# Two-layer trunk with indexed sparse attention, gated convolution and gated recurrence

A Trainium2 kernel in Tile, and a series of changes to it. Each change is traced through the code, then its result is given.

The kernel walks the step list `EVEN`: `stripe` streams weights from DRAM, splits them into two float16 parts and accumulates three products per tile on `P`, while `S` and `V` evacuate the PSUM banks. Each `stripe` advances `clock[0]` by its matmul time, and side work (`dots`, `select`, `keys_values`, the attention blocks, the layer norm) is queued with `at` and traced in time order by `catch_up`. SBUF and PSUM tiles come from pools whose tags hold a fixed number of slots, so the order of tracing fixes the order in which tiles of a tag take those slots. Data dependences between tiles are tracked automatically, and `issue_after` adds queue order on one engine. A second list, `later`, holds copying and accumulating DMAs on `G` that build the `esum` weight sums in DRAM, a few per `send`.

## The inputs

The reference program's inputs, by name, type and shape:

~~~text
x: float32 [1, 512, 2048]
meta_tokens: float32 [16, 2048]
norm_gain: float32 [2, 2048]
final_norm_gain: float32 [2048]
rel_bias_table: float32 [32, 8]
w_in_even: float32 [1, 2048, 6480]
conv_w: float32 [1, 31, 1024]
conv_b: float32 [1, 1024]
conv_ln_gain: float32 [1, 1024]
conv_ln_bias: float32 [1, 1024]
kv_norm_gain: float32 [1, 256]
w_uk: float32 [1, 8, 256, 128]
w_uv: float32 [1, 8, 256, 128]
w_out_even: float32 [1, 2048, 2048]
w_in_odd: float32 [1, 2048, 8192]
lb_logits: float32 [2, 2048]
rec_norm_gain: float32 [1, 2048]
w_out_odd: float32 [1, 2048, 2048]
~~~

## The kernel

This version passes the check below. Parts that the changes do not touch are left out, as marked.

~~~python
import math
from contextlib import ExitStack
import numpy as np
import concourse.bass as bass
import concourse.bass_isa as bass_isa
import concourse.tile as tile
from concourse import mybir
from concourse._compat import with_exitstack
F32 = mybir.dt.float32
F32R = mybir.dt.float32r
F16 = mybir.dt.float16
U8 = mybir.dt.uint8
I32 = mybir.dt.int32
BF16 = mybir.dt.bfloat16
AF = mybir.ActivationFunctionType
OP = mybir.AluOpType
AX = mybir.AxisListType.X
SEQ = 512
NM = 16
T = SEQ + NM
HT = T // 2
D = 2048
KT = D // 128
HB = 8
NB = 4
TOPK = 128
CW = 31
NEG = -1e30
TAKEN = -3e38
BIG = 3e38
EPS = 1e-6
LN_EPS = 1e-5
BL = 1056
BOFF = 527
LEVELS = (1, 2, 4, 8, 16, 32, 64)
KS, QS = 2.0 ** 14, 1.0
EROLE = {"gt": "em", "gb": "em", "qh": "em", "rstd": "em", "u": "em",
         "z": "ec", "acc": "ec", "sq": "ec",
         "Kh": "ek", "Vt": "ek",
         "kih": "ei", "kil": "ei", "wiT": "ei", "ki": "ei", "rt": "ei", "m8": "ei",
         "mask0": "ei", "mask1": "ei", "mask2": "ei", "mask3": "ei"}
EVEN = "g0 s0 g1 s1 g2 s2 g3 s3 s4 s5 s6 s7 k0 k1 k2 k3 h0 h1 h2 g4 g5 h3 g6 h4 g7 h5 n0 h6 h7".split()
STAGE = ([([128, T], "z", 8)] * 8 + [([128, T], "Kh", 3)] * 3 + [([128, 5, 128], "Vt", 3)] * 3
         + [([128, T], "L", 5)] * 2)
V_G0, V_G1, V_GF = 0, 16, 32
V_CW = 48
V_CB = V_CW + 8 * CW
V_LG = V_CB + 8
V_LB = V_LG + 8
V_KV = V_LB + 8
V_LL0 = V_KV + 2
V_LL1 = V_LL0 + 16
V_RG = V_LL1 + 16
NV = V_RG + 16
S_KW, S_QI, S_C, S_GLU, S_GQ, S_GA = 0, 3, 1, 11, 27, 43
S_OE = 51
S_FQV = 67
S_G = S_FQV + 48
S_OO = S_G + 16
NS = S_OO + 16
@with_exitstack
def trunk_kernel(ctx: ExitStack, tc: tile.TileContext, x: bass.AP, w: bass.AP, wukv: bass.AP,
# ... lines 63 to 65 left out
    V, S, G, P, Q = nc.vector, nc.scalar, nc.gpsimd, nc.tensor, nc.sync
    def band(level):
        return tc.high_priority(level * 1000000)
    WGT, EVAC, SIDE, CONV = 5, 4, 3, 2
    consts = ctx.enter_context(tc.tile_pool(name="consts", bufs=1, side="left"))
    wpool = ctx.enter_context(tc.tile_pool(name="wpool", bufs=3, side="left"))
    main_ps = ctx.enter_context(tc.tile_pool(name="main_ps", bufs=3, space=bass.MemoryType.PSUM))
    side_ps = ctx.enter_context(tc.tile_pool(name="side_ps", bufs=3, space=bass.MemoryType.PSUM))
    dram = ctx.enter_context(tc.tile_pool(name="dram", bufs=1, space=bass.MemoryType.DRAM))
    def cst(shape, dt, name):
        return consts.tile(shape, dt, name=name, bufs=1)
    def ps1():
        return side_ps.tile([128, 512], F32, name="s1", bufs=4)
    def pso():
        return side_ps.tile([128, 512], F32, name="po", bufs=1)
# ... lines 81 to 89 left out
    def ones_of(val, name):
        t = cst([128, 128], F32, name)
        V.memset(t, val)
        return t
# ... lines 94 to 104 left out
    warm_in = wpool.tile([128, 1024], F16, name="wl", bufs=5)[:, :512]
    V.memset(warm_in, 1.0)
    warm = main_ps.tile([128, 512], F32, name="mps", bufs=3)
    for n in [512] * 10 + [264, 264, 512] * 6:
        P.matmul(warm[:, :n], warm_in[:, :128], warm_in[:, :n], start=True, stop=True)
    bandc.__exit__(None, None, None)
    def col(c):
        return vec[:, c:c + 1]
    EXP = float(2 ** 23)
    queued = {}
    def all_sum(out, src, op=None):
        queued["G"] = G.partition_all_reduce(out, src, channels=128, reduce_op=op or bass_isa.ReduceOp.add)
    def half_exponent(u, total):
        V.tensor_scalar(u, total.bitcast(I32), 24, 23, op0=OP.logical_shift_right, op1=OP.logical_shift_left)
    def scale_from(total, name, pool=consts):
        u = pool.tile([128, 1], I32, name=name + "u", bufs=1)
        half_exponent(u, total)
        sc = pool.tile([128, 1], I32, name=name + "s", bufs=1)
        V.tensor_scalar(sc, u, -1.0, 204 * EXP, op0=OP.mult, op1=OP.add)
        back = pool.tile([128, 1], F32, name=name + "b", bufs=1)
# ... lines 125 to 128 left out
    with band(WGT + 1):
        for i, (at, n) in enumerate(((V_G0, 16), (V_G1, 16), (V_LG, 8), (V_LB, 8), (V_KV, 2), (V_RG, 16))):
            V.tensor_reduce(vabs[:, i:i + 1], vec[:, at:at + n], axis=AX, op=OP.max, apply_absolute_value=True)
        V.memset(vabs[:, 6:], 0.0)
        all_sum(vmax, vabs, bass_isa.ReduceOp.absmax)
# ... lines 134 to 137 left out
        gains = cst([128, 2, 16], F32, "gains")
        for i, at in enumerate((V_G0, V_G1)):
            V.tensor_scalar(gains[:, i, :], vec[:, at:at + 16], xscale[i][0], None, op0=OP.mult)
    stat = cst([128, 3, 16], F32, "stat")
    with band(WGT + 1):
        V.memset(stat, 0.0)
    with band(CONV):
        V.tensor_scalar(vec[:, V_CW:V_CB], vec[:, V_CW:V_CB], 0.5, None, op0=OP.mult)
    def load_raw(s, pieces=1):
        w32 = wpool.tile([128, 2048], F32, name="w32", bufs=3)
        n = 2048 // pieces
        for i in range(pieces):
            queued["Q"] = Q.dma_start(w32[:, i * n:(i + 1) * n], w[s, :, i * n:(i + 1) * n])
        return w32
    def square_sum(src, ss):
        junk = wpool.tile([128, 2048], BF16, name="junk", bufs=1)
        S.activation(junk[:, :src.shape[-1]], src, AF.Square, accum_out=ss)
    def scales(total, back):
        u = wpool.tile([128, 1], I32, name="u", bufs=4)
        half_exponent(u, total)
        sc = wpool.tile([128, 1], I32, name="sc", bufs=4)
        V.tensor_scalar(sc, u, -1.0, 204 * EXP, op0=OP.mult, op1=OP.add)
        inv = wpool.tile([128, 1], I32, name="inv", bufs=4)
        V.tensor_scalar(inv, u, back, None, op0=OP.add)
        return sc.bitcast(F32), inv.bitcast(F32)
    def split_weights(src, sc):
        hi = wpool.tile([128, 1024], F16, name="wh", bufs=5)
        lo = wpool.tile([128, 1024], F16, name="wl", bufs=5)
        queued["S"] = S.activation(hi, src, AF.Identity, scale=sc)
        V.scalar_tensor_tensor(lo, src, sc, hi, op0=OP.mult, op1=OP.subtract)
        return hi, lo
    def behind(name):
        return tc.issue_after(queued[name].ins) if name in queued else ExitStack()
    def load(s, back, keep=None, known=None):
        w32 = load_raw(s)
        if known is None:
            ss = wpool.tile([128, 1], F32, name="ss", bufs=4)
            with behind("S"):
                square_sum(w32, ss)
            total = wpool.tile([128, 1], F32, name="tot", bufs=4) if keep is None else keep
# ... lines 178 to 182 left out
    flow, clock, tasks = [], [0.0], []
    def at(us, job):
        tasks.append((us, len(tasks), job))
    def catch_up(last=False):
        tasks.sort(key=lambda v: v[:2])
        while tasks and (last or tasks[0][0] < clock[0]):
            us, _, job = tasks.pop(0)
            after = next((i for t, i in flow if t >= us), None)
            with tc.issue_after(after.ins) if after is not None else ExitStack():
                job()
            tasks.sort(key=lambda v: v[:2])
    def bank():
        return main_ps.tile([128, 512], F32, name="mps", bufs=3)
    def columns(wide):
        return (slice(0, HT), slice(HT, T)) if wide else (slice(NM, T),)
    def stripe(s, X, back, wide=True, order=(0, 1), ring=None, keep=None, known=None):
        catch_up()
        cols = columns(wide)
        ring = [r or bank for r in ring or (None, None)]
        parts = [(r(), sl) for r, sl in zip(ring, cols)]
        parts = [(p[:, :sl.stop - sl.start], sl) for p, sl in parts]
        with band(WGT):
            hi, lo, inv = load(s, back, keep, known)
        for n, half in enumerate(order):
            for o, sl in parts:
                for k in range(8):
                    kt = half * 8 + k
                    xh, xl = X[kt]
                    ws = slice(k * 128, k * 128 + 128)
                    if xh.shape[-1] == SEQ:
                        sl = slice(0, SEQ)
                    P.matmul(o, hi[half][:, ws], xh[:, sl], start=n == 0 and k == 0, stop=False)
                    P.matmul(o, hi[half][:, ws], xl[:, sl], start=False, stop=False)
                    mm = P.matmul(o, lo[half][:, ws], xh[:, sl], start=False, stop=n == 1 and k == 7)
                    clock[0] += 3 * o.shape[-1] / 2350
                    flow.append((clock[0], mm))
        return parts, inv
# ... lines 220 to 236 left out
    def put(dst, parts, inv):
        o = T - dst.shape[-1]
        for p, sl in parts:
            S.activation(dst[:, sl.start - o:sl.stop - o], p[:dst.shape[0]], AF.Identity, scale=inv)
    def evac(dst, parts, rstd):
        o = T - dst.shape[-1]
        for p, sl in parts:
            V.tensor_tensor(dst[:, sl.start - o:sl.stop - o], p[:dst.shape[0]], rstd[:dst.shape[0], sl],
                            op=OP.mult)
    def split_rounded(pool, src):
        xh = pool.tile([128, T], F32R, name="ch", bufs=2)
        xl = pool.tile([128, T], F32R, name="cl", bufs=2)
        S.activation(xh, src, AF.Identity)
        V.tensor_tensor(xl, src, xh.bitcast(F32), op=OP.subtract)
        return xh, xl
    def split(pair, src, scale):
        xh, xl = pair[:, 0, :], pair[:, 1, :]
        S.activation(xh, src, AF.Identity, scale=scale)
        V.scalar_tensor_tensor(xl, src, scale, xh, op0=OP.mult, op1=OP.subtract)
        return xh, xl
    def mean_bcast(ones, src, tmp, n=T, ring=(None, None)):
        pieces = []
        step = HT if n == T else n
        for o in range(0, n, step):
            p = (ring[len(pieces)] or ps1)()
            for j, s in enumerate(src):
                P.matmul(p[:, :step], ones, s[:, o:o + step], start=j == 0, stop=j == len(src) - 1)
            pieces.append((p[:, :step], slice(o, o + step)))
        return pieces
    def rstd_from(pieces, dst, eps, tmp=None):
        for p, sl in pieces:
            S.activation(dst[:, sl], p, AF.Ln, bias=eps)
            done = S.activation(dst[:, sl], dst[:, sl], AF.Exp, scale=-0.5)
            if tmp is not None:
                t = tmp[:, sl]
                S.activation(t, dst[:, sl], AF.Square)
                V.scalar_tensor_tensor(t, p, eps, t, op0=OP.add, op1=OP.mult)
                S.activation(t, t, AF.Identity, scale=-0.5, bias=c15)
                V.tensor_tensor(dst[:, sl], dst[:, sl], t, op=OP.mult)
        return done
    bdram = dram.tile([HB, 16, BL], F32, name="bdram")
    mbd = dram.tile([HB, 128, T], F32, name="mbd")
    h1d = dram.tile([KT, 128, T], F32, name="h1d")
    osum = [[dram.tile([128, 1024], F32, name=f"os{p}{i}") for i in range(4)] for p in range(7)]
    esum = [[dram.tile([128, 1024], F32, name=f"es{p}{i}") for i in range(4)] for p in range(8)]
    def sum_steps(sa, sb, d, first=0):
        k1, k2 = slice(first, first + 1024), slice(1024 - first, 2048 - first)
        a1, a2, b1, b2 = w[sa, :, k1], w[sa, :, k2], w[sb, :, k1], w[sb, :, k2]
        return [[(d[0], b1, 0), (d[2], a1, 0)], [(d[0], b2, 1), (d[2], b1, 1)], [(d[1], d[0], 0)],
                [(d[1], a1, 1)], [(d[3], d[1], 0)], [(d[3], a2, 1)]]
    def waves(first, sums, at=0):
        steps = [sum_steps(first + 2 * p, first + 2 * p + 1, d, at) for p, d in enumerate(sums)]
        return [t for h in range(len(sums) + 5) for p in range(len(sums)) if 0 <= h - p < 6 for t in steps[p][h - p]]
    def send(todo, n, name="G"):
        with band(CONV), behind(name):
            for _ in range(min(n, len(todo))):
                dst, src, add = todo.pop(0)
                G.dma_start(dst, src, accum_op=OP.add if add else OP.bypass)
    xp = ctx.enter_context(tc.tile_pool(name="xp", bufs=KT, side="left"))
    r1 = tc.tile_pool(name="r1", bufs=2, side="left")
    E = r1.__enter__()
    ev = ExitStack()
    epools = {"es": E, "ek": E}
    def et(shape, dt, name, bufs):
        return epools[EROLE.get(name, "es")].tile(shape, dt, name=name, bufs=bufs)
    for role in ("ec", "ei", "em"):
        epools[role] = ev.enter_context(tc.tile_pool(name=role, bufs=2, side="right"))
    def wide(dt=F32):
        return E.tile([128, 2 * T], dt, name="pa", bufs=4)
# ... lines 306 to 308 left out
    with band(WGT + 1):
        for k in range(KT):
# ... lines 311 to 318 left out
            if k in (3, 10):
                wc.append(load_raw(S_C + k // 10))
            xin.append(hin)
    sums = []
    with band(EVAC):
        for k in range(KT):
            if k in {0:("acc",2),6:("acc",2),11:("L",5)}:
                acc0 = et([128, T], F32, *{0:("acc",2),6:("acc",2),11:("L",5)}[k])
                sums.append(acc0)
                S.activation(acc0, xin[k], AF.Square)
            else:
# ... lines 330 to 333 left out
    with band(EVAC):
        queued["S"] = rstd_from(mean_bcast(ones_d, sums, None, ring=(pso, ps1)), rstd0, eps_r)
    with band(WGT):
        for k in range(KT):
            t = et([128, T], F32, "sq", 3)
            V.tensor_tensor(t, xin[k], rstd0, op=OP.mult)
            X0.append(split(xp.tile([128, 2, T], F16, name="x", bufs=KT), t, gains[:, 0, k:k + 1]))
    def bias_rows(h, q0, nq, s0, ns):
        return bass.AP(tensor=bdram.tensor,
                       offset=bdram.offset + h * 16 * BL + s0 - q0 + BOFF,
                       ap=[[BL - 8, nq // 8], [-1, 8], [1, ns]])
    def wk(t):
        return NM + 128 * (t + 1)
    kw = et([128, T], F32, "qh", 2)
# ... lines 348 to 352 left out
    with band(SIDE):
        p = ps1()
        with behind("P"):
          for t in range(NB):
            P.transpose(p[:, t * NM:(t + 1) * NM], kw[64:80, NM + 128 * t:NM + 128 * (t + 1)],
# ... lines 358 to 362 left out
        kih = epools["ei"].tile([128, T], F32R, name="kih", bufs=1)
        kil = epools["ei"].tile([128, T], F32R, name="kil", bufs=1)
# ... lines 365 to 372 left out
    for j in range(2):
# ... lines 374 to 376 left out
        with band(SIDE):
            sq = et([128, T], F32, "sq", 3)
            S.activation(sq, c, AF.Square)
        cn.append(c)
        csq.append(sq)
    with band(SIDE):
        mf = et([128, T], F32, "z", 8)
# ... lines 384 to 397 left out
    CX = []
    with band(SIDE):
        rc = et([128, T], F32, "acc", 2)
        rstd_from(mean_bcast(ones_c, csq, None), rc, eps_r, et([128, T], F32, "sq", 3))
        for j in range(2):
            V.scalar_tensor_tensor(cn[j], cn[j], col(V_KV + j), rc, op0=OP.mult, op1=OP.mult)
            CX.append(split_rounded(E, cn[j]))
    blocks = [(0, NM)] + [(NM + 128 * b, 128) for b in range(NB)]
    def keys_values(pr):
        with band(WGT):
            w32 = wpool.tile([128, 2048], F32, name="w32", bufs=3)[:, :1024]
            Q.dma_start(w32, wukv[pr])
            hi = E.tile([128, 1024], F32R, name="uh", bufs=1)
            lo = E.tile([128, 1024], F32R, name="ul", bufs=1)
            S.activation(hi, w32, AF.Copy)
            V.tensor_tensor(lo, w32, hi.bitcast(F32), op=OP.subtract)
            ss = wpool.tile([128, 1], F32, name="ss", bufs=4)
            square_sum(w32[:, 512:], ss)
            all_sum(stat[:, 2, pr:pr + 1], ss)
        Ks = []
        for hh in range(2):
            Kh = et([128, T], F32, "Kh", 3)
            for half in range(2):
                sl = slice(half * HT, half * HT + HT)
                p = ps1()
                n = 0
                for k in range(2):
                    ws = slice((2 * hh + k) * 128, (2 * hh + k + 1) * 128)
                    for a, b in ((hi, 0), (hi, 1), (lo, 0)):
                        P.matmul(p[:, :HT], a[:, ws], CX[k][b][:, sl], start=n == 0, stop=n == 5)
                        n += 1
                S.activation(Kh[:, sl], p[:, :HT], AF.Copy, scale=128.0 ** -0.5)
            Ks.append(Kh)
        Vs = [et([128, 5, 128], F32, "Vt", 3) for _ in range(2)]
        for Vh in Vs:
            G.memset(Vh[:, 0, :], 0.0)
        for i, (s0, ns) in enumerate(blocks):
            p = ps1()
            n = 0
            for k in range(2):
                ws = slice(512 + k * 256, 512 + (k + 1) * 256)
                for a, b in ((hi, 0), (hi, 1), (lo, 0)):
                    P.matmul(p[:ns, :256], CX[k][b][:, s0:s0 + ns], a[:, ws], start=n == 0, stop=n == 5)
                    n += 1
            for hh in range(2):
                S.activation(Vs[hh][:ns, i, :], p[:ns, hh * 128:(hh + 1) * 128], AF.Copy)
        return Ks, Vs
    M = []
    for t in range(NB):
        m = et([128, wk(t)], F32, f"mask{t}", 1)
        with band(SIDE):
            G.memset(m, 0.0)
            G.memset(m[:64, wk(t) - 64:], NEG)
        M.append(m)
    def scores(j):
        ps, inv = stripe(S_QI + j, X0, back0, wide=False)
        catch_up()
        send(later, 2)
        qab = E.tile([128, 2 * SEQ], F32R, name=("uh", "ul")[j % 2], bufs=1)
        qa, qb = qab[:, :SEQ], qab[:, SEQ:]
        ql = wide(F32R)[:, :SEQ]
        lo, up = slice(0, 64), slice(64, 128)
        with band(EVAC):
            for q, hi, lw, hf, other in ((qa, qa, ql, lo, up), (qb, ql, qb, up, lo)):
                S.activation(hi[hf], ps[0][0][hf], AF.Identity, scale=inv[hf])
                V.scalar_tensor_tensor(lw[hf], ps[0][0][hf], inv[hf], hi[hf].bitcast(F32),
                                       op0=OP.mult, op1=OP.subtract)
                G.dma_start(q[other], ql[hf])
        def dots(t, hh):
            h, W = 2 * j + hh, wk(t)
            q = (qa, qb)[hh]
            qs = slice(128 * t, 128 * (t + 1))
            with band(SIDE):
                for s0, s1 in (((0, W),) if W <= 512 else ((0, HT), (HT, W))):
                    p = ps1()
                    se = max(s1, s0 + 256)
                    P.matmul(p[:, :se - s0], q[:, qs], kih[:, s0:se], start=True, stop=False)
                    P.matmul(p[:, :se - s0], q[:, qs], kil[:, s0:se], start=False, stop=True)
                    r = et([128, T], F32, "sq", 3)
                    S.activation(r[:, :s1 - s0], p[:, :s1 - s0], AF.Relu)
                    V.scalar_tensor_tensor(M[t][:, s0:s1], r[:, :s1 - s0], wiT[:, t, h:h + 1],
                                           M[t][:, s0:s1], op0=OP.mult, op1=OP.add)
        for t in range(NB):
            for hh in range(2):
                at(clock[0] + 7.0 + 1.2 * (2 * t + hh), lambda t=t, hh=hh: dots(t, hh))
    def select(t):
        with band(SIDE):
            for _ in range(TOPK // 8):
                m8 = et([128, 8], F32, "m8", 2)
                V.max(m8, M[t])
                V.match_replace(M[t], m8, M[t], TAKEN)
            V.tensor_scalar(M[t], M[t], -2e38, NEG, op0=OP.is_gt, op1=OP.mult)
            V.memset(M[t][:64, wk(t) - 64:], NEG)
    def select_later(t):
        at(clock[0] + 9.0 + 2.4 * t, lambda: select(t))
    Z = []
    def glu(i):
        ps, inv = stripe(S_GLU + 2 * i, X0, half0)
        g = et([128, T], F32, "gt", 3)
        with band(EVAC):
            for p, sl in ps:
                S.activation(g[:, sl], p, AF.Tanh, scale=inv)
        aside(i > 3)
        ps, inv = stripe(S_GLU + 2 * i + 1, X0, back0)
        aside(i > 3)
        v = et([128, T], F32, "gt", 3)
        u = et([128, CW - 1 + T], F32, "u", 2)
        with band(EVAC):
            put(v, ps, inv)
            V.memset(u[:, :CW - 1], 0.0)
            V.scalar_tensor_tensor(u[:, CW - 1:], g, 1.0, v, op0=OP.add, op1=OP.mult)
        z = et([128, T], F32, "z", 8)
        eng = V
        with band(CONV):
            eng.tensor_scalar(z, u[:, :T], col(V_CW + i * CW), col(V_CB + i), op0=OP.mult, op1=OP.add)
            for j in range(1, CW):
                eng.scalar_tensor_tensor(z, u[:, j:j + T], col(V_CW + i * CW + j), z,
                                         op0=OP.mult, op1=OP.add)
        Z.append(z)
    def gate(s, name, keep=None, known=None):
        ps, inv = stripe(s, X0, back0, keep=keep, known=known)
        catch_up()
        dst = et([128, T], F32, name, 2)
        a = et([128, T], F32, "gt", 3)
        with band(EVAC):
            put(a, ps, inv)
            S.activation(dst, a, AF.Tanh, scale=0.5)
            V.scalar_tensor_tensor(dst, dst, 1.0, a, op0=OP.add, op1=OP.mult)
        return dst
    MB = []
    def attend(h, qh, gb, Kh, Vt):
        state = {}
        base = clock[0]
        def softmax(t, nq, q0, W):
            e = et([128, T], F32, "L", 5)
            queued[f"B{h}"] = G.dma_start(e[:nq, :W], bias_rows(h, q0, nq, 0, W))
            if t < NB:
                queued["B"] = G.dma_start(e[:, :W], M[t], accum_op=OP.add)
                if h >= 6:
                    send(later, 1, "B")
            L = e
            st = et([128, 4], F32, "st", 3)
            parts = ((0, W),) if W <= 512 else ((0, HT), (HT, W))
            for i, (s0, s1) in enumerate(parts):
                p = ps1()
                P.matmul(p[:nq, :s1 - s0], qh[:, q0:q0 + nq], Kh[:, s0:s1], start=True, stop=True)
                V.tensor_tensor_reduce(L[:nq, s0:s1], p[:nq, :s1 - s0], e[:nq, s0:s1], -1.0,
                                       st[:nq, i - 1:i] if i else BIG, OP.add, OP.min,
                                       st[:nq, i:i + 1])
# ... lines 547 to 552 left out
        def rows(t):
            with band(SIDE):
                if t == NB:
                    state[t] = softmax(t, NM, 0, NM)
                else:
                    state[t] = softmax(t, 128, NM + 128 * t, wk(t))
        def turn(t):
            L = state[t]
            with band(SIDE):
                pt = et([128, 5, 128], F32, "pt", 2)
                p = ps1()
                if t == NB:
                    P.transpose(p[:NM, :NM], L[:NM, :NM], ident[:NM, :NM])
                    V.tensor_copy(pt[:NM, 0, :NM], p[:NM, :NM])
                else:
                    for j in range(t + 1):
                        P.transpose(p[:, j * 128:(j + 1) * 128], L[:, NM + 128 * j:NM + 128 * (j + 1)], ident)
                    S.activation(pt[:, 1:t + 2, :], p[:, :128 * (t + 1)], AF.Copy)
                    p = ps1()
                    P.transpose(p[:, :128], L[:, :128], ident)
                    S.activation(pt[:, 0, :], p[:, :128], AF.Copy)
            state[t] = pt
        def values(t):
            pt = state[t]
            with band(SIDE):
                if t < NB:
                    if t == 0:
                        state["o"] = pso()
                    for j in range(t + 2):
                        P.matmul(state["o"][:, 128 * t:128 * (t + 1)], Vt[:, j, :], pt[:, j, :],
                                 start=j == 0, stop=j == t + 1)
                    if t == NB - 1:
                        mb = state["mb"] = et([128, T], F32, "L", 5)
                        V.tensor_tensor(mb[:, NM:], state["o"], gb[:, NM:], op=OP.mult)
                    return
                mb = state["mb"]
                p = ps1()
                P.matmul(p[:, :NM], Vt[:NM, 0, :], pt[:NM, 0, :NM], start=True, stop=True)
                V.tensor_tensor(mb[:, :NM], p[:, :NM], gb[:, :NM], op=OP.mult)
                if h < 7:
                    Q.dma_start(mbd[h], mb)
                else:
                    MB.append(mb)
        for t in range(NB + 1):
            start = base + 3.0 + 3.6 * t
            at(start, lambda t=t: rows(t))
            at(start + 5.5, lambda t=t: turn(t))
            at(start + 8.5, lambda t=t: values(t))
    def head(h):
        def both():
            with band(SIDE):
                kv.append(keys_values(h // 2))
        if h % 2 == 0:
            at(clock[0] + (10.0 if h else 17.5), both)
        gb = gate(S_GQ + 2 * h, "gb", stat[:, 1, h:h + 1])
        aside(True)
        ps, inv = stripe(S_GQ + 2 * h + 1, X0, back0)
        catch_up()
        aside(True)
        qh = et([128, T], F32, "qh", 2)
        with band(EVAC):
            put(qh, ps, inv)
        attend(h, qh, gb, kv[-1][0][h % 2], kv[-1][1][h % 2])
    kv = []
    gas = cst([128, 24], F32, "gas")
    gaq = cst([128, 4, 10], I32, "gaq")
    gasum = gaq[:, 3, :].bitcast(F32)
    seen = []
    left = [(S_GA + i, n) for i in range(8) for n in range(2)] + [(S_OE + i, n) for i in range(4) for n in range(2)]
    def foreseen(sl, src):
        with band(EVAC):
            V.tensor_reduce(gasum[:, sl], src, axis=AX, op=OP.add)
            all_sum(gasum[:, sl], gasum[:, sl])
            half_exponent(gaq[:, 0, sl], gasum[:, sl])
            V.tensor_scalar(gaq[:, 1, sl], gaq[:, 0, sl], -1.0, 204 * EXP, op0=OP.mult, op1=OP.add)
    def foresee():
        with band(CONV), behind("S"):
            while seen:
                square_sum(*seen.pop(0))
            if left:
                s, n = left.pop(0)
                raw = wide()[:, :1024]
                S.dma_start(raw, w[s, :, 1024 * n:1024 * (n + 1)])
                seen.append((raw, gas[:, 23 - len(left):24 - len(left)]))
        if len(left) == 7:
            foreseen(slice(0, 8), gas[:, :16].rearrange("p (a b) -> p a b", b=2))
            V.tensor_scalar(gaq[:, 2, :8], gaq[:, 0, :8], back0, None, op0=OP.add)
    def aside(late):
        send(later, 1 if late else 2)
        if late:
            foresee()
    rz = None
    def layer_norm():
        def mean():
            with band(CONV):
                zs = et([128, T], F32, "acc", 2)
                V.tensor_tensor(zs, Z[0], Z[1], op=OP.add)
                for i in range(2, 8):
                    V.tensor_tensor(zs, zs, Z[i], op=OP.add)
                mu = et([128, T], F32, "acc", 2)
                for p, sl in mean_bcast(ones_a, [zs], None):
                    S.activation(mu[:, sl], p, AF.Copy)
                vs_ = et([128, T], F32, "acc", 2)
                for i in range(8):
                    V.tensor_tensor(Z[i], Z[i], mu, op=OP.subtract)
                    if i == 0:
                        S.activation(vs_, Z[i], AF.Square)
                    else:
                        sq = et([128, T], F32, "sq", 3)
                        S.activation(sq, Z[i], AF.Square)
                        V.tensor_tensor(vs_, vs_, sq, op=OP.add)
            return vs_
        def spread(vs_):
            nonlocal rz
            with band(CONV):
                rz = et([128, T], F32, "acc", 2)
                rstd_from(mean_bcast(ones_a, [vs_], None), rz, eps_l)
        kept = []
        at(clock[0] + 18.0, lambda: kept.append(mean()))
        at(clock[0] + 38.0, lambda: spread(kept[0]))
    def mix_scale():
        with band(SIDE):
            sums = cst([128, 8], F32, "mxb")
            for i in range(3):
                V.tensor_reduce(sums[:, i:i + 1], stat[:, i, :], axis=AX, op=OP.add)
            c = [sums[:, i:i + 1] for i in range(8)]
            sq = [vmax[:, i:i + 1] for i in range(6)]
            V.tensor_scalar(c[3], sq[2], 2048.0, None, op0=OP.mult)
            V.scalar_tensor_tensor(c[3], sq[3], 2.0, c[3], op0=OP.mult, op1=OP.add)
            V.tensor_tensor(c[3], c[3], c[0], op=OP.mult)
            V.scalar_tensor_tensor(c[4], c[2], 256.0, sq[4], op0=OP.mult, op1=OP.mult)
            V.tensor_tensor(c[4], c[4], c[1], op=OP.mult)
            V.tensor_tensor(c[3], c[3], c[4], op=OP.add)
            V.scalar_tensor_tensor(c[5], c[3], 16 * 2049.0, sq[0], op0=OP.mult, op1=OP.mult)
            mscale, mback = scale_from(c[5], "mx")
            V.tensor_scalar(c[6], mscale, 0.25, None, op0=OP.mult)
            V.tensor_scalar(c[7], mscale, 0.5, None, op0=OP.mult)
        return c[6], c[7], mback
    later = waves(S_OE, esum, 1024)
    for step in EVEN:
        what, i = step[0], int(step[1:])
        if what == "n":
# ... lines 695 to 703 left out
    XA = [None] * 8
    PA, PB, PC, PD = ([None] * 8 for _ in range(4))
    def stage(i):
        if i == 7:
            XA[i] = MB[0]
            return
        shape, dt, name, bufs = (([128, CW - 1 + T], F32, "u", 2), ([128, T], F32R, "kih", 1),
                                 ([128, T], F32R, "kil", 1))[(0, 0, 1, 2, 0, 0, 1)[i]]
        XA[i] = et(shape, dt, name, bufs)[:, :T].bitcast(F32)
        with band(SIDE), behind("B6" if i < 4 else "B7"):
            G.dma_start(XA[i], mbd[i])
    whole, parts = [], []
    def form(half=False):
        if half:
            return parts.pop(0)
        if not whole:
            return xp.tile([128, 2, T], F16, name="x", bufs=KT)
        return whole.pop(0)()
    def slot(name, shape, bufs, dt=F32):
        def get():
            t = et(shape, dt, name, bufs)
            if len(shape) > 2:
                t = t.rearrange("p a b -> p (a b)")
            return t[:, :T].bitcast(F16).rearrange("p (a b) -> p a b", a=2)
        return get
    def attention_form(i):
        x = XA[i]
        with band(SIDE):
            V.tensor_tensor(x[:, t2], x[:, t1], x[:, t2], op=OP.subtract)
            if i % 2 == 0:
                pairs_of.append(wide().bitcast(F16).rearrange("p (c a b) -> p c a b", c=2, a=2))
            PA[i] = split(pairs_of[-1][:, i % 2], x, mxq[1])
    def mixed_forms(i):
        x, z = XA[i], MA[i]
        with band(SIDE):
            PB[i] = split(form(), z, mxq[0])
            V.scalar_tensor_tensor(z[:, t2], x[:, t2], 2.0, z[:, t2], op0=OP.mult, op1=OP.add)
            V.scalar_tensor_tensor(x[:, t1], x[:, t1], 2.0, z[:, t2], op0=OP.mult, op1=OP.subtract)
            V.tensor_tensor(z[:, t1], z[:, t1], z[:, t2], op=OP.subtract)
            PC[i] = split(form(), z, mxq[0])
            if not parts:
                last = xp.tile([128, 2, T], F16, name="x", bufs=KT).rearrange("p a b -> p (a b)")
                parts.extend(last[:, c * T:(c + 1) * T].rearrange("p (a b) -> p a b", a=2) for c in range(2))
            PD[i] = split(form(True), x[:, t1], mxq[0])
    pairs_of = []
    whole.extend(slot(n, [128, T], 2, F32R) for n in ("ch", "ch", "cl", "cl"))
    KV = [slot("Kh", [128, T], 3), slot("Vt", [128, 5, 128], 3)]
    whole.extend(KV * 2)
    whole.extend([slot("L", [128, T], 5)] * 4 + [slot("pt", [128, 5, 128], 2)] * 2 + KV)
    for name in ("uh", "ul"):
        u = E.tile([128, 1024], F32R, name=name, bufs=1).bitcast(F16)
        parts.extend(u[:, c * T:(c + 1) * T].rearrange("p (a b) -> p a b", a=2) for c in range(3))
    MA = []
    for i in range(8):
        ga = gate(S_GA + i, "qh", known=(gasc[:, i:i + 1], gainv[:, i:i + 1]))
        for n in ((0, 1, 2, 3), (4,), (5,), (), (), (), (6,), (7,))[i]:
            stage(n)
        if i < 6:
            attention_form(i)
        with band(SIDE):
            z = Z[i]
            V.tensor_tensor(z, z, rz, op=OP.mult)
            S.activation(z, z, AF.Identity, scale=col(V_LG + i), bias=col(V_LB + i))
            th = et([128, T], F32, "gt", 3)
            S.activation(th, z, AF.Tanh, scale=0.5)
            V.scalar_tensor_tensor(z, th, 1.0, z, op0=OP.add, op1=OP.mult)
            V.tensor_tensor(z, z, ga, op=OP.mult)
        MA.append(z)
        if i >= 6:
            attention_form(i)
        mixed_forms(i)
    catch_up(True)
    ev.close()
    r2 = tc.tile_pool(name="r2", bufs=1, side="right", reuse_waits="tile")
    r2p = r2.__enter__()
    up = tc.tile_pool(name="up", bufs=2, side="right", reuse_waits="tile")
    U = up.__enter__()
    rstd1 = r2p.tile([128, T], F32, name="rstd1", bufs=1)
    back1 = xscale[1][1]
    gss = r2p.tile([128, 16, 2], F32, name="gss", bufs=1)
    gstat = r2p.tile([128, 16], F32, name="gstat", bufs=1)
    oss = r2p.tile([128, 16, 2], F32, name="oss", bufs=1)
    raws = []
    def early_load(s):
        for o in (0, 1024):
            raw = ht([128, 1024], F32, "gw", 2)
            S.dma_start(raw, w[s, :, o:o + 1024])
            raws.append(raw)
    H1 = []
    HIN = []
    def residual0(name="h1", bufs=12):
        hin = U.tile([128, T], F32, name=name, bufs=bufs)
        G.dma_start(hin, x[len(HIN)])
        HIN.append(hin)
    with band(EVAC), behind("B7"):
        residual0("h0", 2)
        residual0("h0", 2)
        acc1 = U.tile([128, T], F32, name="acc1", bufs=1)
        U.tile([128, 1024], F32, name="w4", bufs=4)
        U.tile([128, T], F32, name="sq1", bufs=2)
        residual0("h2", 2)
        residual0("h2", 2)
    spare = []
    def half_load(src):
        if not spare:
            t = wpool.tile([128, 2048], F32, name="w32", bufs=3)
            spare.extend((t[:, 1024:], t[:, :1024]))
        t = spare.pop()
        Q.dma_start(t, src)
        return t
# ... lines 814 to 821 left out
    def cut(X, sl):
        return [(xh[:, sl], xl[:, sl]) for xh, xl in X]
    def add(dst, p, scale):
        V.scalar_tensor_tensor(dst, p, scale, dst, op0=OP.mult, op1=OP.add)
    def first_square(n):
# ... lines 827 to 829 left out
        else:
            sq = U.tile([128, T], F32, name="sq1", bufs=2)
# ... lines 832 to 834 left out
    def fourth(src):
        t = U.tile([128, 1024], F32, name="w4", bufs=4)
        Q.dma_start(t, src)
        return t
    def pair_begin(p):
        w11, w12, w22 = w[S_OE + 2 * p, :, 1024:], w[S_OE + 2 * p, :, :1024], w[S_OE + 2 * p + 1, :, :1024]
        with band(WGT):
            w11, s1 = half_load(w11), half_load(esum[p][0])
            ninv = wpool.tile([128, 1], F32, name="ninv", bufs=4)
            if p < 2:
# ... lines 845 to 848 left out
            else:
                w12, w22 = fourth(w12), fourth(w22)
                ss = wpool.tile([128, 4], F32, name="ss4", bufs=2)
                with behind("S"):
                    for i, v in enumerate((w11, s1, w12, w22)):
                        square_sum(v, ss[:, i:i + 1])
                one = wpool.tile([128, 2], F32, name="ss", bufs=4)
# ... lines 856 to 858 left out
            V.tensor_scalar(ninv, inv, -1.0, None, op0=OP.mult)
            return (w11, s1, w12, w22), (sc, inv, ninv)
    def pair_corner(p, raw, scale, ring):
        sc, inv, ninv = scale
        with band(WGT):
            w11, s1 = split_weights(raw[0], sc), split_weights(raw[1], sc)
        with band(EVAC), behind("G"):
            while len(HIN) < min(KT, 2 * p + 4):
                residual0()
# ... lines 868 to 870 left out
        with band(EVAC):
            c1 = U.tile([128, T], F32, name="sq1", bufs=2)[:, :HT]
# ... lines 873 to 875 left out
            V.tensor_tensor(hb2, hb2, c1[:, None, :].to_broadcast([128, 2, HT]), op=OP.subtract)
        product(c, s1, y1)
        with band(EVAC):
            add(hb[:, t2], c, ninv)
        return a, b, c
    def pair_rest(p, raw, scale, banks, following):
# ... lines 882 to 885 left out
        with band(WGT):
            vs = [half_load(v) if p < 2 or i in (0, 2, 3) else v
                  for i, v in enumerate((d[1], raw[2], d[2], d[3], raw[3]))]
            s2, w12, s3 = [split_weights(v, sc) for v in vs[:3]]
        nxt = pair_begin(following) if following < 8 else None
        with band(WGT):
            s4, w22 = [split_weights(v, sc) for v in vs[3:]]
        for bank_, wt, xs, first, dst, scl in ((b, s2, u2, True, ha[:, t2], ninv), (a, w12, x21, False, ha[:, t1], inv),
                                               (b, s3, z3, False, hb[:, t2], inv), (c, s4, x22, False, ha[:, t2], inv),
                                               (b, w22, z4, False, hb[:, t1], inv)):
            product(bank_, wt, xs, start=first)
# ... lines 897 to 927 left out
    with band(WGT):
        for n in range(KT):
            t = U.tile([128, 1024], F32, name="w4", bufs=4)[:, :T]
            V.tensor_tensor(t, H1[n], rstd1, op=OP.mult)
            X1.append(split(xp.tile([128, 2, T], F16, name="x", bufs=KT), t, gains[:, 1, n:n + 1]))
    up.__exit__(None, None, None)
    r1.__exit__(None, None, None)
    hp = ctx.enter_context(tc.tile_pool(name="hp", bufs=2, side="left", reuse_waits="tile"))
    def ht(shape, dt, name, bufs=1):
        return hp.tile(shape, dt, name=name, bufs=bufs)
# ... lines 938 to 963 left out
    ON = []
    nlev = [0]
    def halves(ap, m):
        v = ap.rearrange("p (n a m) -> p n a m", a=2, m=m)
        return v[:, :, 0, :], v[:, :, 1, :]
    def split16(hi, lo, src, scale):
        S.activation(hi, src, AF.Copy, scale=scale)
        V.scalar_tensor_tensor(lo, src, scale, hi, op0=OP.mult, op1=OP.subtract)
    def pairs(out, kh, kl, qh, ql):
        P.matmul(out, kh, qh, start=True, stop=False)
        P.matmul(out, kh, ql, start=False, stop=False)
        return P.matmul(out, kl, qh, start=False, stop=True)
    def rec_head(h, fz, q, v):
# ... lines 977 to 1004 left out
        A = ht([128, NB, 128], F32, "A", 2)
        kb, fb = k[:, NM:], f[:, NM:]
        def parts(slot, m, kall, q0):
            kh, kl, qh, ql = cur
            sel = (lambda t: t) if kall else (lambda t: halves(t, m)[0])
            split16(sel(kh[:, slot, :]), sel(kl[:, slot, :]), sel(kb), KS)
            split16(*[t[:, slot, :].rearrange("p (n m) -> p n m", m=m) for t in (qh, ql)], q0, QS)
# ... lines 1012 to 1118 left out
    HS = SEQ // 2
    MO = [None] * 16
    FA = [None] * 8
    FB = [None] * 8
    SLOTS = ["kt0h", "kt0l", "kt1h", "kt1l", "sh", "sl"] + [n for n in ("vt", "kk", "A", "f", "k") for _ in range(2)]
    SHAPE = {"vt": [128, 5, 128], "kk": [128, 4, 128], "A": [128, 4, 128], "f": [128, T], "k": [128, T],
# ... lines 1125 to 1215 left out
    def residual(n):
        H2[n] = xp.tile([128, SEQ], F32, name="x", bufs=KT)
        G.dma_start(H2[n], h1d[n, :, NM:])
    def pair_weights(p):
        sa, sb, d = S_OO + 2 * p, S_OO + 2 * p + 1, osum[p]
        with band(WGT):
            return [split_weights(half_load(v), osc[:, p:p + 1])
                    for v in (w[sa, :, :1024], d[0], d[1], w[sa, :, 1024:], d[2], d[3], w[sb, :, 1024:])]
# ... lines 1224 to 1264 left out
    with band(WGT):
        for n in (KT - 2, KT - 1):
            residual(n)
        W = {n: load(S_OO + n, oback, known=(osc[:, 7:8], oinv[:, 7:8])) for n in (KT - 2, KT - 1)}
    for c in range(2):
# ... lines 1270 to 1290 left out
        with band(EVAC if c else SIDE):
            at = 0
            for g, size in enumerate((4, 4, 4, 2, 2) if c else (2,) * 8):
                if c == 0:
                    o = ht([128, T], F32, "ta" if g % 2 else "fz", 2)
                elif g < 3:
                    o = wpool.tile([128, 2048], F32, name="w32", bufs=3)
                else:
                    o = wpool.tile([128, 1024], F16, name=("wh", "wl")[g - 3], bufs=5).bitcast(F32)
# ... lines 1300 to 1305 left out
def _bucket(d):
    n = np.abs(d)
    b = np.minimum(n, 8)
    for lim in (12, 16, 23, 32, 46, 64, 91):
        b = b + (n >= lim)
    return b + 16 * (d > 0)
# ... lines 1312 to 1344 left out
    def cols(v):
        return np.asarray(v).reshape(-1, 128).T
# ... lines 1347 to 1363 left out
_ORDER = ["x", "w", "wukv", "vecs", "relt", "onehot", "ident", "lmask"]
def kernel(**inputs):
# ... lines 1366 to 1371 left out
    for name in _ORDER:
        arrays[f"in_{name}_dram"] = lay[name]
        args.append(nc.dram_tensor(f"in_{name}_dram", lay[name].shape,
                                   mybir.dt.from_np(lay[name].dtype), kind="ExternalInput").ap())
    args.append(nc.dram_tensor("out_0_dram", (KT, 128, SEQ), F32, kind="ExternalOutput").ap())
# ... lines 1377 to 1382 left out
~~~

## The check

Each version is built for the chip and then run in the instruction-level simulator with its race detector on. The run must end, and the outputs must be finite and agree with the reference within bounds. A version can fail by a data race (a PSUM bank conflict among them), a semaphore race, a deadlock, NaN or inf, wrong values, a read of memory that it has not written, or a refusal by the build. The simulator fills memory that was never written with NaN and refuses most reads of bytes that still belong to an earlier tile. Tile gives a tile its slot at its first write; tiles of one tag take their slots in the order in which the code first writes them, while other ready work may be reordered; a deadlock over slots is found when the kernel is built.

## Change 1, to the kernel above

~~~diff
--- before.py
+++ after.py
@@ -39,7 +39,7 @@
          "Kh": "ek", "Vt": "ek",
          "kih": "ei", "kil": "ei", "wiT": "ei", "ki": "ei", "rt": "ei", "m8": "ei",
          "mask0": "ei", "mask1": "ei", "mask2": "ei", "mask3": "ei"}
-EVEN = "g0 s0 g1 s1 g2 s2 g3 s3 s4 s5 s6 s7 k0 k1 k2 k3 h0 h1 h2 g4 g5 h3 g6 h4 g7 h5 n0 h6 h7".split()
+EVEN = "g0 s0 g1 s1 g2 s2 s3 s4 s5 s6 s7 k0 k1 k2 k3 g3 g4 h0 h1 h2 g5 h3 g6 h4 g7 h5 n0 h6 h7".split()
 STAGE = ([([128, T], "z", 8)] * 8 + [([128, T], "Kh", 3)] * 3 + [([128, 5, 128], "Vt", 3)] * 3
          + [([128, T], "L", 5)] * 2)
 V_G0, V_G1, V_GF = 0, 16, 32
@@ -487,7 +487,7 @@
                 V.max(m8, M[t])
                 V.match_replace(M[t], m8, M[t], TAKEN)
             V.tensor_scalar(M[t], M[t], -2e38, NEG, op0=OP.is_gt, op1=OP.mult)
-            V.memset(M[t][:64, wk(t) - 64:], NEG)
+            queued["K"] = V.memset(M[t][:64, wk(t) - 64:], NEG)
     def select_later(t):
         at(clock[0] + 9.0 + 2.4 * t, lambda: select(t))
     Z = []
@@ -497,9 +497,9 @@
         with band(EVAC):
             for p, sl in ps:
                 S.activation(g[:, sl], p, AF.Tanh, scale=inv)
-        aside(i > 3)
+        aside(i > 2)
         ps, inv = stripe(S_GLU + 2 * i + 1, X0, back0)
-        aside(i > 3)
+        aside(i > 2)
         v = et([128, T], F32, "gt", 3)
         u = et([128, CW - 1 + T], F32, "u", 2)
         with band(EVAC):
@@ -507,12 +507,11 @@
             V.memset(u[:, :CW - 1], 0.0)
             V.scalar_tensor_tensor(u[:, CW - 1:], g, 1.0, v, op0=OP.add, op1=OP.mult)
         z = et([128, T], F32, "z", 8)
-        eng = V
-        with band(CONV):
-            eng.tensor_scalar(z, u[:, :T], col(V_CW + i * CW), col(V_CB + i), op0=OP.mult, op1=OP.add)
+        catch_up()
+        with band(CONV), behind("K"):
+            V.tensor_scalar(z, u[:, :T], col(V_CW + i * CW), col(V_CB + i), op0=OP.mult, op1=OP.add)
             for j in range(1, CW):
-                eng.scalar_tensor_tensor(z, u[:, j:j + T], col(V_CW + i * CW + j), z,
-                                         op0=OP.mult, op1=OP.add)
+                V.scalar_tensor_tensor(z, u[:, j:j + T], col(V_CW + i * CW + j), z, op0=OP.mult, op1=OP.add)
         Z.append(z)
     def gate(s, name, keep=None, known=None):
         ps, inv = stripe(s, X0, back0, keep=keep, known=known)
@@ -594,16 +593,16 @@
                 else:
                     MB.append(mb)
         for t in range(NB + 1):
-            start = base + 3.0 + 3.6 * t
+            start = base + ((3.0, 8.0, 13.0, 20.0, 22.0)[t] if h == 0 else 3.0 + 3.6 * t)
             at(start, lambda t=t: rows(t))
-            at(start + 5.5, lambda t=t: turn(t))
+            at(start + 6.0, lambda t=t: turn(t))
             at(start + 8.5, lambda t=t: values(t))
     def head(h):
         def both():
             with band(SIDE):
                 kv.append(keys_values(h // 2))
         if h % 2 == 0:
-            at(clock[0] + (10.0 if h else 17.5), both)
+            at(clock[0] + 10.0, both)
         gb = gate(S_GQ + 2 * h, "gb", stat[:, 1, h:h + 1])
         aside(True)
         ps, inv = stripe(S_GQ + 2 * h + 1, X0, back0)
@@ -668,8 +667,8 @@
                 rz = et([128, T], F32, "acc", 2)
                 rstd_from(mean_bcast(ones_a, [vs_], None), rz, eps_l)
         kept = []
-        at(clock[0] + 18.0, lambda: kept.append(mean()))
-        at(clock[0] + 38.0, lambda: spread(kept[0]))
+        at(clock[0] + 14.0, lambda: kept.append(mean()))
+        at(clock[0] + 32.0, lambda: spread(kept[0]))
     def mix_scale():
         with band(SIDE):
             sums = cst([128, 8], F32, "mxb")
@@ -756,6 +755,7 @@
     MA = []
     for i in range(8):
         ga = gate(S_GA + i, "qh", known=(gasc[:, i:i + 1], gainv[:, i:i + 1]))
+        send(later, 1)
         for n in ((0, 1, 2, 3), (4,), (5,), (), (), (), (6,), (7,))[i]:
             stage(n)
         if i < 6:
~~~

The change moves `g3` and `g4` to just behind the selections, retimes deferred tasks, starts `foresee` at `g3`, puts convolutions behind `queued["K"]`, and adds a `send` per `S_GA` gate stripe. Two things are to be checked: whether every step in `later` is issued before the `esum` tiles are read, and whether all `dots` reading the last `qab` are traced before `keys_values` first writes tags `uh` and `ul`.

`waves` yields 8 pairs of 8 steps, 64 in all. Eight `scores` send 16, `glu(0)` to `glu(2)` send 12, `glu(3)` to `glu(7)` send 10, eight heads send 16, and `softmax` sends 8 for heads 6 and 7: 62. The new `send(later, 1)` runs eight times, so 70 are offered and `min(n, len(todo))` makes the surplus empty. `catch_up(True)` traces the remaining tasks before the code that loads `esum`, so every step precedes its reader.

A wide stripe adds 32 * 3 * 264 / 2350 = 10.785 to the clock. With C the clock after `s7`, its `dots` lie at C + 7.0 to C + 15.4. `glu(3)` reaches C + 21.57, and its `catch_up()` traces them. `h0` begins at C + 43.14, so `both` lies at C + 53.14, after every reader of `uh` and `ul`.

Head 0's last `values` lies 30.5 after its base; the next pair's `both` lies at 31.57, so the `Kh` and `Vt` slots also come free. `turn(t + 2)` still follows `values(t)` in every head, so `pt` needs no third slot. `behind("K")` names a memset already traced, or opens an empty stack.

Verdict: it passes the check.

Result: the version passed the check.

## Change 2, to the kernel above

~~~diff
--- before.py
+++ after.py
@@ -603,11 +603,10 @@
             with band(SIDE):
                 kv.append(keys_values(h // 2))
         if h % 2 == 0:
-            at(clock[0] + (10.0 if h else 17.5), both)
+            at(clock[0] + 10.0, both)
         gb = gate(S_GQ + 2 * h, "gb", stat[:, 1, h:h + 1])
         aside(True)
         ps, inv = stripe(S_GQ + 2 * h + 1, X0, back0)
-        catch_up()
         aside(True)
         qh = et([128, T], F32, "qh", 2)
         with band(EVAC):
~~~

The change schedules `keys_values` 10.0 after the start of every even head, the first included, and drops the `catch_up()` after the second stripe in `head`. Two things are to be checked: whether `both` has appended the pair's tiles before `attend` is passed `kv[-1]`, and whether every `dots` reading the last `qab` is traced before `keys_values` first writes tags `uh` and `ul`.

A wide stripe adds 32 * 3 * 264 / 2350 = 10.785 to `clock[0]`. In an even head `both` is queued at 10.0, and `gate` calls `catch_up()` after its stripe, at 10.785. So `kv` is appended inside `gate`, and `attend` gets the right pair without the dropped call.

The `k` steps queue selections and run no stripe, so `h0` starts at C, the clock after `s7`. The `dots` of `s7` lie at C + 7.0 + 1.2 * (2 * t + hh), and those at 10.6, 11.8, 13.0, 14.2 and 15.4 sort after `both` at C + 10.0. They read the `qab` of `s7`, which holds the one slot of tag `ul`.

`keys_values` writes `hi` into `uh`, free since the `dots` of `s6` end at C + 4.94. Its four `Kh` products take all four `s1` slots with `hi` matmuls, and each then needs `lo`. `lo` needs `ul`, which waits for five `dots`. Those need `s1` tiles, behind five more `s1` tiles of `keys_values`, the first of which already finds no slot. The circle is closed.

Verdict: it deadlocks.

Result: the version deadlocked.

~~~text
DeadlockException: Deadlock detected!
Tile Vt_3973 (needed by I-3975, InstMemset from kernel.py::433) is waiting for a slot of tag 'Vt' (without tag= or offset=, a tile's tag is its name) of pool 'r1' (bufs=3); all of that tag's slots are held by Vt_3039, Vt_3040, Vt_3972.
Tile ul_2998 (needed by I-3000, InstTensorTensor from kernel.py::413) is waiting for a slot of tag 'ul' (without tag= or offset=, a tile's tag is its name) of pool 'r1' (bufs=1); all of that tag's slots are held by ul_2759.
Tile s1_3043 (needed by I-3044, InstMatmult from kernel.py::440) is waiting for a slot of tag 's1' (without tag= or offset=, a tile's tag is its name) of pool 'side_ps' (bufs=4); all of that tag's slots are held by s1_3006, s1_3014, s1_3023, s1_3031.
[cut]
~~~

## Change 3, to the kernel above

~~~diff
--- before.py
+++ after.py
@@ -497,9 +497,9 @@
         with band(EVAC):
             for p, sl in ps:
                 S.activation(g[:, sl], p, AF.Tanh, scale=inv)
-        aside(i > 3)
+        aside(i > 2)
         ps, inv = stripe(S_GLU + 2 * i + 1, X0, back0)
-        aside(i > 3)
+        aside(i > 2)
         v = et([128, T], F32, "gt", 3)
         u = et([128, CW - 1 + T], F32, "u", 2)
         with band(EVAC):
~~~

The change makes both `aside` calls of `glu(3)` late ones, so each sends one step of `later` instead of two and also runs `foresee`. Two things are to be checked: whether the remaining `send` calls still issue every step of `later` before `esum` is read, and whether the `pa` tile kept in `seen` across the following `scores` calls leaves slots for `ql`.

`waves(S_OE, esum, 1024)` builds 8 pairs of 8 steps, 64. The printed sends are: `scores`, 2 in each of eight, 16; `glu(0)` to `glu(2)`, 4 each, 12; `glu(3)` to `glu(7)`, 1 per `aside`, 10; eight heads, 2 each, 16; `softmax`, one for each of four blocks of heads 6 and 7, 8. The sum is 62, so two steps stay in `later`.

`send` pops from the front, and the order of `waves` decides which two remain. At h = 11 the last entry is pair 7's `(d[3], d[1], 0)`, and at h = 12 the only one is `(d[3], a2, 1)`. These are the only writers of `esum[7][3]`, so all 128 * 1024 elements stay unwritten and the tile is NaN throughout.

The `pa` tag has four slots. `seen` keeps one from `glu(3)` until `h0`. Each `ql` is read last by a `G.dma_start` in its own `scores`, so three slots keep turning over and this place holds. The missing steps leave DRAM that was never written.

Verdict: it produces NaN or inf.

Result: the version produced NaN or inf.

~~~text
NonfiniteError: es73_214 has 131072 nan elements, 100%
~~~

## Change 4, to the kernel above

~~~diff
--- before.py
+++ after.py
@@ -507,12 +507,11 @@
             V.memset(u[:, :CW - 1], 0.0)
             V.scalar_tensor_tensor(u[:, CW - 1:], g, 1.0, v, op0=OP.add, op1=OP.mult)
         z = et([128, T], F32, "z", 8)
-        eng = V
-        with band(CONV):
-            eng.tensor_scalar(z, u[:, :T], col(V_CW + i * CW), col(V_CB + i), op0=OP.mult, op1=OP.add)
+        catch_up()
+        with band(CONV), behind("K"):
+            V.tensor_scalar(z, u[:, :T], col(V_CW + i * CW), col(V_CB + i), op0=OP.mult, op1=OP.add)
             for j in range(1, CW):
-                eng.scalar_tensor_tensor(z, u[:, j:j + T], col(V_CW + i * CW + j), z,
-                                         op0=OP.mult, op1=OP.add)
+                V.scalar_tensor_tensor(z, u[:, j:j + T], col(V_CW + i * CW + j), z, op0=OP.mult, op1=OP.add)
         Z.append(z)
     def gate(s, name, keep=None, known=None):
         ps, inv = stripe(s, X0, back0, keep=keep, known=known)
~~~

The change calls `catch_up()` in `glu` just before the convolution, wraps the convolution in `behind("K")`, and writes `V` directly in place of `eng`. Two things are to be checked: whether `behind("K")` gives a usable context when `queued` holds no such entry, and whether the tasks traced ahead of the convolution can obtain their slots without waiting on instructions traced after them.

`behind` returns `tc.issue_after(queued[name].ins) if name in queued else ExitStack()`. No printed line here stores a `"K"` entry, so the convolution runs inside an `ExitStack` with nothing registered, which enters and leaves without effect. `eng` was bound to `V`, so the instructions are the same ones.

The new `catch_up()` runs at the clock left by the second stripe. The next `stripe` would call it at that same clock, and no job queued between lies in the past, so the same tasks are traced, now ahead of 31 convolution instructions. After `s1`, for example, the second stripe of `glu(2)` ends at 21.57 past the queueing, and the `dots` at 11.8 to 15.4 move ahead.

The convolution touches `vec`, `u` and `z`. `dots` uses `s1` and `sq`; `select` uses `m8`; the attention jobs use `L`, `st`, `pt`, `s1` and `po`; `keys_values` uses `w32`, `uh`, `ul`, `Kh`, `Vt`, `s1`, `junk` and small sums. None allocates `u` or `z`, and `mean`, which reads `Z`, is queued only after `g7`. No moved task waits on the convolution.

Verdict: it passes the check.

Result: the version passed the check.

## Change 5, to the kernel above

~~~diff
--- before.py
+++ after.py
@@ -497,9 +497,9 @@
         with band(EVAC):
             for p, sl in ps:
                 S.activation(g[:, sl], p, AF.Tanh, scale=inv)
-        aside(i > 3)
+        aside(i > 2)
         ps, inv = stripe(S_GLU + 2 * i + 1, X0, back0)
-        aside(i > 3)
+        aside(i > 2)
         v = et([128, T], F32, "gt", 3)
         u = et([128, CW - 1 + T], F32, "u", 2)
         with band(EVAC):
@@ -603,11 +603,10 @@
             with band(SIDE):
                 kv.append(keys_values(h // 2))
         if h % 2 == 0:
-            at(clock[0] + (10.0 if h else 17.5), both)
+            at(clock[0] + 10.0, both)
         gb = gate(S_GQ + 2 * h, "gb", stat[:, 1, h:h + 1])
         aside(True)
         ps, inv = stripe(S_GQ + 2 * h + 1, X0, back0)
-        catch_up()
         aside(True)
         qh = et([128, T], F32, "qh", 2)
         with band(EVAC):
@@ -668,8 +667,8 @@
                 rz = et([128, T], F32, "acc", 2)
                 rstd_from(mean_bcast(ones_a, [vs_], None), rz, eps_l)
         kept = []
-        at(clock[0] + 18.0, lambda: kept.append(mean()))
-        at(clock[0] + 38.0, lambda: spread(kept[0]))
+        at(clock[0] + 14.0, lambda: kept.append(mean()))
+        at(clock[0] + 32.0, lambda: spread(kept[0]))
     def mix_scale():
         with band(SIDE):
             sums = cst([128, 8], F32, "mxb")
~~~

The change makes the asides of `glu(3)` late, schedules the first `keys_values` at 10.0, drops a `catch_up()` in `head`, and moves both `layer_norm` tasks earlier. Two things are to be checked: whether every step of `later` is sent before `esum` is read, and whether all `dots` reading the last `qab` are traced before `keys_values` first writes tags `uh` and `ul`.

`later` holds 8 * 8 = 64 steps. `scores` send 16, `glu(0)` to `glu(2)` 12, `glu(3)` to `glu(7)` 10, heads 16, and `softmax` of heads 6 and 7 sends 8: 62. The last two steps, the only writers of `esum[7][3]`, are never issued. That is a fault, but its NaN appears only when the kernel runs, and a slot deadlock is found when it is built.

Let C be the clock after `s7`; the `k` steps add nothing, so `both` is queued at C + 10.0. The `dots` of `s7` at 10.6, 11.8, 13.0, 14.2 and 15.4 sort after it, and they read the `qab` in the single `ul` slot. `uh` is free, as the `dots` of `s6` end at C + 4.94.

In `keys_values` four `Kh` products start on `hi` and occupy all four `s1` slots. Each needs `lo`; `lo` needs `ul`; `ul` needs the five `dots`; and these need `s1` tiles that come after five more of `keys_values`. Nothing in the circle can move, and the second pair's `Vt` and `uh` wait behind it.

Verdict: it deadlocks.

Result: the version deadlocked.

~~~text
DeadlockException: Deadlock detected!
Tile Vt_3979 (needed by I-3981, InstMemset from kernel.py::433) is waiting for a slot of tag 'Vt' (without tag= or offset=, a tile's tag is its name) of pool 'r1' (bufs=3); all of that tag's slots are held by Vt_3043, Vt_3044, Vt_3978.
Tile ul_3002 (needed by I-3004, InstTensorTensor from kernel.py::413) is waiting for a slot of tag 'ul' (without tag= or offset=, a tile's tag is its name) of pool 'r1' (bufs=1); all of that tag's slots are held by ul_2763.
Tile s1_3047 (needed by I-3048, InstMatmult from kernel.py::440) is waiting for a slot of tag 's1' (without tag= or offset=, a tile's tag is its name) of pool 'side_ps' (bufs=4); all of that tag's slots are held by s1_3010, s1_3018, s1_3027, s1_3035.
[cut]
~~~

## Change 6, to the kernel above

~~~diff
--- before.py
+++ after.py
@@ -594,9 +594,9 @@
                 else:
                     MB.append(mb)
         for t in range(NB + 1):
-            start = base + 3.0 + 3.6 * t
+            start = base + ((3.0, 8.0, 13.0, 20.0, 22.0)[t] if h == 0 else 3.0 + 3.6 * t)
             at(start, lambda t=t: rows(t))
-            at(start + 5.5, lambda t=t: turn(t))
+            at(start + 6.0, lambda t=t: turn(t))
             at(start + 8.5, lambda t=t: values(t))
     def head(h):
         def both():
~~~

The change gives head 0 its own start times for the five row blocks and delays every `turn` from 5.5 to 6.0 after its `rows`. Two things are to be checked: whether head 0's last `values` is traced before the next pair's `keys_values` needs its `Kh` and `Vt` slots, and whether each `pt` tile is consumed by `values` before a third `turn` needs its slot.

Let B be the clock after head 0's second stripe. Head 0's `rows` lie at B + 3.0, 8.0, 13.0, 20.0 and 22.0, and its `values` 8.5 later, the last at B + 30.5. Head 1 adds two stripes of 10.785, so `h2` queues `both` at B + 21.57 + 10.0 = B + 31.57. `Kh` and `Vt` have three slots, two held by the first pair; the second tile of the new pair takes head 0's. The last reads are `rows(4)` for `Kh` and `values(4)` for `Vt`, both traced before B + 31.57, so the slots come free.

`pt` has two slots. Head 0's `turn` calls lie at 9, 14, 19, 26 and 28, its `values` at 11.5, 16.5, 21.5, 28.5 and 30.5. Each `turn(t + 2)` follows `values(t)`. Head 1's first `turn` lies at 21.57 + 9.0 = 30.57, after both of the last reads. In other heads `turn(t + 2)` is at 16.2 + 3.6t against `values(t)` at 11.5 + 3.6t.

The single `po` slot is read at 28.5 and next written at 33.07. `L` has five slots, and in the trace order of these head tasks no more than three of its tiles are live at once. Each of these waits points backwards in trace order.

Verdict: it passes the check.

Result: the version passed the check.

## Change 7, to the kernel above

~~~diff
--- before.py
+++ after.py
@@ -39,7 +39,7 @@
          "Kh": "ek", "Vt": "ek",
          "kih": "ei", "kil": "ei", "wiT": "ei", "ki": "ei", "rt": "ei", "m8": "ei",
          "mask0": "ei", "mask1": "ei", "mask2": "ei", "mask3": "ei"}
-EVEN = "g0 s0 g1 s1 g2 s2 g3 s3 s4 s5 s6 s7 k0 k1 k2 k3 h0 h1 h2 g4 g5 h3 g6 h4 g7 h5 n0 h6 h7".split()
+EVEN = "g0 s0 g1 s1 g2 s2 s3 s4 s5 s6 s7 k0 k1 k2 k3 g3 g4 h0 h1 h2 g5 h3 g6 h4 g7 h5 n0 h6 h7".split()
 STAGE = ([([128, T], "z", 8)] * 8 + [([128, T], "Kh", 3)] * 3 + [([128, 5, 128], "Vt", 3)] * 3
          + [([128, T], "L", 5)] * 2)
 V_G0, V_G1, V_GF = 0, 16, 32
@@ -603,7 +603,7 @@
             with band(SIDE):
                 kv.append(keys_values(h // 2))
         if h % 2 == 0:
-            at(clock[0] + (10.0 if h else 17.5), both)
+            at(clock[0] + 10.0, both)
         gb = gate(S_GQ + 2 * h, "gb", stat[:, 1, h:h + 1])
         aside(True)
         ps, inv = stripe(S_GQ + 2 * h + 1, X0, back0)
@@ -668,8 +668,8 @@
                 rz = et([128, T], F32, "acc", 2)
                 rstd_from(mean_bcast(ones_a, [vs_], None), rz, eps_l)
         kept = []
-        at(clock[0] + 18.0, lambda: kept.append(mean()))
-        at(clock[0] + 38.0, lambda: spread(kept[0]))
+        at(clock[0] + 14.0, lambda: kept.append(mean()))
+        at(clock[0] + 32.0, lambda: spread(kept[0]))
     def mix_scale():
         with band(SIDE):
             sums = cst([128, 8], F32, "mxb")
~~~

The change moves `g3` to just before `g4` and both ahead of `h0`, schedules the first `keys_values` at 10.0, and moves both `layer_norm` tasks earlier. Two things are to be checked: whether every `dots` reading the last `qab` is traced before `keys_values` first writes tags `uh` and `ul`, and whether all eight `Z` tiles are appended and convolved in trace order before `mean` reads them.

Let C be the clock after `s7`. Its `dots` are queued at C + 7.0 + 1.2 * (2 * t + hh), the last at C + 15.4. A wide stripe adds 32 * 3 * 264 / 2350 = 10.785, so `glu(3)` ends at C + 21.57, and the `catch_up()` that opens the first stripe of `glu(4)` traces every remaining one. `h0` starts at C + 43.14 and queues `both` at C + 53.14. The `dots` of `s6` end earlier still. When `keys_values` first writes `hi` and `lo`, the readers of the `qab` tiles in `uh` and `ul` are all traced and already have their places in the `s1` order.

`glu` traces its 31 convolution instructions inline and then runs `Z.append(z)`. The new `EVEN` keeps `g0` to `g7` in rising order, so `Z[i]` still belongs to `i`. `g7` stands before `h5`, and `n0` after both, so `mean`, at 14.0 past `n0`, is traced with eight entries in `Z`. `spread` at 32.0 follows it, and the tracked reads of each `z` wait for its convolution. `glu(3)` still sends four steps, so `later` empties at 64.

Verdict: it passes the check.

Result: the version passed the check.

## Change 8, to the kernel above

~~~diff
--- before.py
+++ after.py
@@ -668,8 +668,8 @@
                 rz = et([128, T], F32, "acc", 2)
                 rstd_from(mean_bcast(ones_a, [vs_], None), rz, eps_l)
         kept = []
-        at(clock[0] + 18.0, lambda: kept.append(mean()))
-        at(clock[0] + 38.0, lambda: spread(kept[0]))
+        at(clock[0] + 14.0, lambda: kept.append(mean()))
+        at(clock[0] + 32.0, lambda: spread(kept[0]))
     def mix_scale():
         with band(SIDE):
             sums = cst([128, 8], F32, "mxb")
~~~

The change queues the `layer_norm` tasks earlier, `mean` at 14.0 instead of 18.0 and `spread` at 32.0 instead of 38.0. Two things are to be checked: whether `mean` is traced after all eight convolutions and before `spread` reads `kept[0]`, and whether the `acc` and `s1` tiles first written at the new positions get slots without waiting on tasks traced later.

`EVEN` places `n0` after `g7` and `h5`. Each `glu` traces its convolution inline and appends to `Z`, so all eight tiles exist when the tasks are queued. With N the clock at `n0`, a wide stripe adds 10.785. `mean` at N + 14.0 is traced by the `catch_up()` after the second stripe of `h6`, at N + 21.57. `spread` at N + 32.0 is traced in the `gate` of `h7`, at N + 32.35. So `kept[0]` exists, and `rz` is set before the loop that multiplies by it.

`acc` has two slots, and no attention job uses the tag. `zs` and `mu` take them. `vs_` takes the slot of `zs`, whose last reader is the `mean_bcast` matmul, and `rz` takes that of `mu`, whose eight subtracts lie in `mean`. All these are traced earlier.

`s1` has four slots, and every job that writes an `s1` tile also traces its readers. A tile held when `mean` or `spread` begins therefore depends on nothing traced later. The sums need only `Z`, produced by earlier convolutions, so the two `s1` tiles of each `mean_bcast` are filled and released.

Verdict: it passes the check.

Result: the version passed the check.
